# A change to a kernel

A Trainium2 kernel in raw Bass. Each change is traced through the code before it is run; then its result is given, and at the end why.

## The inputs

From the reference program:

~~~python
D_MODEL = 1024
BATCH = 1
SEQ = 128
DEPTH = 2
DEC_BATCH = 1
DEC_SEQ = 256
PAST_LEN = 128
GRID_W = 64
N_MIXERS = 2
N_LAYERS_A = (DEPTH + 1) // 2
N_LAYERS_B = DEPTH // 2
HD_A = 64
H_A = D_MODEL // (2 * HD_A)
H_B = 16
HD_B = D_MODEL // H_B
NA_KH = 8
NA_KW = 16
ROPE_BASE = 10000.0
N_GROUPS = 4
EXP_PER_GROUP = 8
N_EXPERTS = N_GROUPS * EXP_PER_GROUP
TOP_K = 2
D_EXPERT = 512
MOE_BLOCK = 128
Q_BLOCK = 128
LN_EPS = 1e-5
DEEPNORM_ALPHA = (2.0 * DEPTH) ** 0.25
DEEPNORM_BETA = (8.0 * DEPTH) ** -0.25
kernel_name = 'hybrid_diffattn_natten_hmoe_prefix_step'
_drawn_inputs = setup_inputs
def setup_inputs(seed: int = 0) -> dict:
    key = jax.random.key(seed)
    ks = jax.random.split(key, 26)
    f32 = jnp.float32
    D = D_MODEL
    def nrm(k, shape, scale):
        return jax.random.normal(k, shape, f32) * scale
    return {
        'x_prompt': nrm(ks[0], (BATCH, SEQ, D), 1.0),
        'x_sample': nrm(ks[1], (DEC_BATCH, DEC_SEQ, D), 1.0),
        'cache_a_k': nrm(ks[2], (DEC_BATCH, N_LAYERS_A, PAST_LEN, 2 * H_A, HD_A), 1.0),
        'cache_a_v': nrm(ks[3], (DEC_BATCH, N_LAYERS_A, PAST_LEN, H_A, 2 * HD_A), 1.0),
        'cache_b_k': nrm(ks[4], (DEC_BATCH, N_LAYERS_B, PAST_LEN, H_B, HD_B), 1.0),
        'cache_b_v': nrm(ks[5], (DEC_BATCH, N_LAYERS_B, PAST_LEN, H_B, HD_B), 1.0),
        'c': nrm(ks[6], (DEC_BATCH, D), 1.0),
        'c_ctx': nrm(ks[7], (D,), 1.0),
        'w_ada': nrm(ks[8], (DEPTH, D, 6 * D), 0.5 * D ** -0.5),
        'b_ada': nrm(ks[9], (DEPTH, 6 * D), 0.02),
        'ln_g': 1.0 + nrm(ks[10], (DEPTH, 2, D), 0.02),
        'ln_b': nrm(ks[11], (DEPTH, 2, D), 0.02),
        'w_qkv_a': nrm(ks[12], (N_LAYERS_A, D, 3 * D), D ** -0.5),
        'lam_a': nrm(ks[13], (N_LAYERS_A, 4, HD_A), 0.1),
        'subln_a': 1.0 + nrm(ks[14], (N_LAYERS_A, 2 * HD_A), 0.02),
        'w_o_a': nrm(ks[15], (N_LAYERS_A, D, D), DEEPNORM_BETA * D ** -0.5),
        'w_qkv_b': nrm(ks[16], (N_LAYERS_B, D, 3 * D), D ** -0.5),
        'rpb_b': nrm(ks[17], (N_LAYERS_B, H_B, 2 * NA_KH - 1, 2 * NA_KW - 1), 0.02),
        'w_o_b': nrm(ks[18], (N_LAYERS_B, D, D), DEEPNORM_BETA * D ** -0.5),
        'w_rg': nrm(ks[19], (DEPTH, D, N_GROUPS), D ** -0.5),
        'b_rg': nrm(ks[20], (DEPTH, N_GROUPS), 0.01),
        'w_re': nrm(ks[21], (DEPTH, D, N_EXPERTS), D ** -0.5),
        'b_re': nrm(ks[22], (DEPTH, N_EXPERTS), 0.01),
        'w_gate': nrm(ks[23], (DEPTH, N_EXPERTS, D, D_EXPERT), D ** -0.5),
        'w_up': nrm(ks[24], (DEPTH, N_EXPERTS, D, D_EXPERT), D ** -0.5),
        'w_down': nrm(ks[25], (DEPTH, N_EXPERTS, D_EXPERT, D), DEEPNORM_BETA * D_EXPERT ** -0.5),
    }
def setup_inputs(seed=0):
    import zlib
    import numpy as np
    out = dict(_drawn_inputs(seed))
    spreads = {}
    factors = {'cache_b_k': 6.238,
     'cache_b_v': 5.197,
     'lam_a': 8.0,
     'subln_a': 31.501,
     'rpb_b': 200.0,
     'b_rg': 54.463,
     'b_re': 64.0}
    for name, (base, spread) in spreads.items():
        noise = np.random.default_rng([zlib.crc32(name.encode()), seed]).standard_normal(out[name].shape)
        drawn = base * np.exp(spread * noise) if base else spread * noise
        out[name] = jnp.asarray(drawn.astype(out[name].dtype))
    for name, factor in factors.items():
        out[name] = (out[name] * factor).astype(out[name].dtype)
    return out
~~~

## The kernel

This version passes the check below. Parts that the changes do not touch are left out, as marked.

~~~python
from contextlib import ExitStack
import math
import numpy as np
import concourse.bass as bass
from concourse import mybir
P = 128
D = 1024
KD = D // P
NT = 3
LAYERS = 2
HEADS = 16
HD = 64
# ... lines 13 to 20 left out
G = 4
BLK = P // G
FW = DE // G
W = 2 * FW
WD = D // G
NB = (NT * P * TOPK + NE * (BLK - 1)) // BLK
NBX = NB + 2
RING = 6
BASE = (RING, 0, 2 * RING)
# ... lines 30 to 50 left out
NTHR = NT * P // BLK
N_CUM = NE + BUFS
C_ID, C_POS, C_TRI, C_ONE, C_IOTA, C_TOK, C_ROPE, C_WIN, C_BASE, C_LOW, C_THR, C_SPARE, C_SKIP, C_PIECE, C_SEL, C_PAR, C_ZERO = np.cumsum(
# ... lines 54 to 62 left out
def constants():
# ... lines 64 to 66 left out
    c[:, C_POS:C_POS + P] = p[None, :] % BLK
# ... lines 68 to 82 left out
    c[:, C_THR:C_THR + NTHR] = BLK * np.arange(NTHR)[None, :]
# ... lines 84 to 86 left out
    c[:, C_SPARE] = TOPK * NT * P + 1 + p % BLK
    c[:, C_SKIP] = 2.0 * NT * P * (p % BLK)
    c[:, C_PIECE] = p // BLK
    for j in range(G):
        c[j, C_SEL + j * BLK:C_SEL + j * BLK + 2] = 1.0
    return c
def backbone_kernel(nc, x_prompt, x_sample, cache_a_k, cache_a_v, cache_b_k, cache_b_v, c, c_ctx,
# ... lines 94 to 97 left out
    with ctx:
        def sb(name, shape, dt=F32):
            return ctx.enter_context(nc.sbuf_tensor(name, shape, dt))
# ... lines 101 to 103 left out
        def sem(name):
            return ctx.enter_context(nc.semaphore(name))
        def sem2(name):
            return [sem(f"{name}_{l}") for l in range(LAYERS)]
        cst = sb("cst", [P, C_ZERO])
        x = sb("x", [P, NT, D])
        modb = sb("modb", [P, 4, D])
        wr = sb("wr", [P, LAYERS, KD, NG + NE])
        br = sb("br", [P, LAYERS, NG + NE])
        condr = sb("condr", [P, 2, KD])
        cond = sb("cond", [P, KD, BLK])
        modT = sb("modT", [P, 2, 2, KD])
        lnc = sb("lnc", [P, 2, KD])
        nmr = sb("nmr", [P, NT])
        lamb = sb("lamb", [P, 4 * HD])
        lam = sb("lam", [P, 4])
        negm = sb("negm", [P, 2, 2])
        most = sb("most", [P, 4])
        sums = sb("sums", [P, 2, 2, PAIRS])
        sqs = sb("sqs", [P, 2, 4])
        hvar = sb("hvar", [P, 4])
        hrs = sb("hrs", [P, 2, 4])
        htmp = sb("htmp", [P, 4])
        hpol = sb("hpol", [P, 4])
        subc = sb("subc", [P, KD])
        rsum = sb("rsum", [P, 2 * HEADS])
        st = sb("st", [P, 4, 6])
        mv = sb("mv", [P, NT, 2])
        var = sb("var", [P, 8])
        newt = sb("newt", [P, 8])
        rstd = sb("rstd", [P, 8])
        gatew = sb("gatew", [P, 2, NT])
        sloti = sb("sloti", [P, 2 * NT], I32)
        tokf = sb("tokf", [P, NBX + 8])
        gatef = sb("gatef", [P, NBX + 8])
# ... lines 139 to 144 stand in the diff
        qkv, hT, qT, kT, kctx, vctx, o = overlay([
            ("qkv", [P, NT, 3 * D], F32), ("hT", [P, KD, NT * P], F32), ("qT", [P, KD, NT * P], F32),
            ("kT", [P, KD, 4 * P], F32), ("kctx", [P, D], F32), ("vctx", [P, D], F32), ("o", [P, NT, D], F32)])
        sb("large_region", [P, 2 * RING * CH])
        rope, t1 = overlay([("rope", [P, 4, 512], F32), ("t1", [P, D], F32)])
        (btab,) = overlay([("btab", [P, HEADS * BM * GRID_W], F32)])
        yo, xg, place, tokens, xs, gt, _, mst, mbias, sg, hp, hm = overlay([
            ("yo", [P, 2, WD], F32), ("xg", [P, LANES, WD], F32),
            ("place", [P, NT * P], F32), ("tokens", [P, NT * P], F32), ("xs", [P, KD, BLK], F32), ("gt", [P, 2, WD], F32),
            ("small_gap", [P, 3136 - ((LANES + 4) * WD + KD * BLK + 2 * NT * P)], F32), ("mst", [P, 2, 512], F32),
            ("mbias", [G, 2, 512], F32), ("sg", [P, FW], F32), ("hp", [P, FW], F32), ("hm", [P, G, BLK], F32)])
        sb("small_region", [P, 6144])
        hTf = hT[:, :, :].rearrange("p k n -> p (k n)")
        prob = [hTf[:, 768 * i:768 * (i + 1)].rearrange("p (h n) -> p h n", h=2) for i in range(2)]
# ... lines 159 to 164 stand in the diff
        def tile_ps(t):
            return ps_t[:, 1024 * t:1024 * (t + 1)]
        def acc_at(j, t):
            return (j, t * WD) if t < 2 else (4 + j // 2, j % 2 * WD)
        def acc_tile(t):
            if t < 2:
                return ps[:, 0:G, t * WD:(t + 1) * WD]
            return ps[:, G:G + 2, :].rearrange("p b (j w) -> p (b j) w", w=WD)
        ident = cst[:, C_ID:C_ID + P]
        ones = cst[:, C_ONE:C_ONE + P]
        tri = cst[:, C_TRI:C_TRI + P]
        mdram = nc.dram_tensor("mdram", (LAYERS, 2, 6 * D), F32).ap()
        xmod = nc.dram_tensor("xmod", (NT * P, D), F32).ap()
        bpad = nc.dram_tensor("bpad", (2, HEADS * BM, BREP, P), F32).ap()
        ld_small = sem("ld_small")
        ld_x, ld_wr, cond_zero, lnc_ld = sem("ld_x"), sem("ld_wr"), sem("cond_zero"), sem("lnc_ld")
        st_land = [sem(f"st_land{i}") for i in range(RING)]
# ... lines 182 to 188 stand in the diff
        lam_rdy = sem("lam_rdy")
        pad_done, x2_done = sem("pad_done"), sem("x2_done")
        gt_ld, x2_added = sem("gt_ld"), sem("x2_added")
        bias_ld = sem("bias_ld")
        ld_cond = sem("ld_cond")
        out_done = sem("out_done")
        ctx_ld = sem2("ctx_ld")
        h_rdy, hT_ps, hT_rdy = sem2("h_rdy"), sem2("hT_ps"), sem2("hT_rdy")
        qkv_done, qkv_ev = sem2("qkv_done"), sem2("qkv_ev")
        wo_done = sem2("wo_done")
        roped = sem("roped")
# ... lines 200 to 204 left out
        rt_pe, rt_dve, rt_act = sem2("rt_pe"), sem2("rt_dve"), sem("rt_act")
        tab_rdy, tok_rdy, rt_free = sem("tab_rdy"), sem("tok_rdy"), sem("rt_free")
        lg_rdy, sel_rdy, key_rdy, key_ps = sem("lg_rdy"), sem("sel_rdy"), sem("key_rdy"), sem("key_ps")
        moe_land = [[sem(f"moe_land{l}_{i}") for i in range(RING)] for l in range(LAYERS)]
        gu_used, dn_used = sem2("gu_used"), sem2("dn_used")
        idx_rdy = sem2("idx_rdy")
        gath = [[sem(f"gath{l}_{i}") for i in range(LANES)] for l in range(LAYERS)]
        xs_rdy, sg_rdy, hm_rdy = sem2("xs_rdy"), sem2("sg_rdy"), sem2("hm_rdy")
        yo_rdy, y_added, y_third = sem2("yo_rdy"), sem2("y_added"), sem2("y_third")
        pe_steps = sem("pe_steps")
        pool_steps, sp_steps = sem("pool_steps"), sem("sp_steps")
        sq_done, sq_rdy, hn_rdy = sem("sq_done"), sem("sq_rdy"), sem("hn_rdy")
        x_rdy, nmr_rdy = sem2("x_rdy"), sem("nmr_rdy")
        h_last, y_out = sem("h_last"), sem("y_out")
        QKV_A = KD
        WO0 = [QKV_A + 12 + 4 * KD]
        ADA1 = WO0[0] + WO_N
        QKV_B = ADA1 + KD
        WO0.append(QKV_B + 12)
        MOE0 = [QKV_B, WO0[1] + WO_N]
        def qkv_chunk(l, c):
            return QKV_B + c if l else QKV_A + 3 * c + 2 * max(c - 8, 0)
        def ada_chunk(i, k):
# ... lines 228 to 242 stand in the diff
        UNITS = NT * PAIRS
        ADA_BANK = (6, 6, 7, 6, 7, 1)
        def wait_chunk(eng, n):
            eng.wait_ge(st_land[n % RING], 16 * (n // RING + 1))
        def table(eng, col, lo, hi):
            return eng.value_load(tabi[0:1, bass.ds(col, 1)] if not isinstance(col, int) else tabi[0:1, col:col + 1],
                                  min_val=lo, max_val=hi)
        def wait_apart(eng, step, s, value):
            eng.wait_ge(s, value)
            eng.sem_inc(step, 1)
        def taken(l, s, start):
            return (gu_used[l], start * 2 + (s // 2 + 1)) if s < GU else (dn_used[l], start * 2 + (s - GU + 1))
        def read_up(b):
            return b * 2 + 4
        block = ctx.enter_context(nc.Block())
        @block.sync
        def _(sp):
            def load_ada(i, k):
# ... lines 261 to 267 stand in the diff
                    .then_inc(st_land[n % RING], 16)
            for k in range(KD):
                load_ada(0, k)
            for l in range(LAYERS):
                wq = w_qkv[l].rearrange("a (k p) n -> p (a k) n", k=KD)
                for cidx in range(12):
                    n = qkv_chunk(l, cidx)
                    g, ck = cidx // 4, cidx % 4
                    sp.wait_ge(st_free, n + 1)
                    if l and cidx < RING:
                        wait_apart(sp, sp_steps, *taken(0, n % RING, n_all))
                    sp.dma_start(raw[:, n % RING, :].rearrange("p (k n) -> p k n", k=2),
                                 wq[:, 2 * ck:2 * ck + 2, g * D:(g + 1) * D]).then_inc(st_land[n % RING], 16)
# ... lines 281 to 284 left out
                for c in range(WO_N):
                    n = WO0[l] + c
                    sp.wait_ge(st_free, n + 1)
                    sp.dma_start(raw[:, n % RING, :].rearrange("p (k n) -> p k n", k=2),
                                 wo[:, 2 * c:2 * c + 2, :]).then_inc(st_land[n % RING], 16)
# ... lines 290 to 292 left out
                def load(i, e, base, freed):
                    landed = i * 16
                    for s in range(RING):
                        if freed is None:
                            last = MOE0[l] - 1 - (MOE0[l] - 1 - s) % RING if i == 1 else MOE0[l] - 1 - (KD if l == 0 else 0)
                            sp.wait_ge(st_free, RING + last + 1)
# ... lines 299 to 325 left out
                with sp.Fori(BUFS, n_load) as i:
                    load(i, table(sp, T_LIST + i, 0, NE - 1), table(sp, T_BASE + i, 0, 2 * RING),
                         table(sp, T_FREE + i, 0, NB))
                landed = n_load * 16
                for s in range(RING):
                    wait_apart(sp, sp_steps, moe_land[l][s], landed)
                for s in range(RING):
                    sp.sem_inc(moe_land[l][s], 16 * (LEAST - 2))
# ... lines 334 to 339 left out
        def _(pool):
# ... lines 341 to 348 left out
            def rows(l, cnd, vec):
                return mdram[l, cnd:cnd + 1, vec * D:(vec + 1) * D].to_broadcast([P, D])
            def load_mod(l, stage):
                for cnd in range(2):
                    for i, vec in enumerate((3 * stage + 1, 3 * stage)):
                        pool.dma_start(modb[:, 2 * cnd + i, :], rows(l, cnd, vec)).then_inc(mod_ld, 16)
            def load_gates(l):
                for cnd in range(2):
                    pool.dma_start(lnb[:, cnd, :], rows(l, cnd, 2)).then_inc(lnb_ld, 16)
            def load_gate_pieces(l):
                for cnd in range(2):
                    for j in range(G):
                        pool.dma_start(gt[j * BLK:(j + 1) * BLK, cnd, :],
                                       mdram[l, cnd:cnd + 1, 5 * D + j * WD:5 * D + (j + 1) * WD].to_broadcast([BLK, WD]))\
# ... lines 363 to 366 left out
            def chain(ins):
                pool.drain()
                return ins
            for l in range(LAYERS):
                ck, cv = ((cache_a_k, cache_a_v), (cache_b_k, cache_b_v))[l]
                if l == 0:
                    pool.wait_ge(st_free, RING + KD)
                pool.dma_start(kctx[:, :], ck[0, 0].rearrange("t h d -> t (h d)")).then_inc(ctx_ld[l], 16)
# ... lines 375 to 379 left out
                    pool.wait_ge(mblk_saved[1], 96)
                    for hf in range(2):
                        for qh in range(BREP):
                            src = bass.AP(tensor=bpad.tensor, offset=hf * HEADS * BM * BREP * P + 63 - 8 * qh,
                                          ap=[[P - 1, 8], [BREP * P, HEADS * BM], [1, GRID_W]])
                            q0 = 64 * hf + 8 * qh
                            pool.dma_start(btab[q0:q0 + 8, :].rearrange("p (a n) -> p a n", n=GRID_W), src)                                .then_inc(bias_ld, 16)
                nk, nv = ((new_a_k, new_a_v), (new_b_k, new_b_v))[l]
                pool.wait_ge(qkv_ev[l], 6)
                pool.dma_start(nk[0, 0].rearrange("t h d -> t (h d)"), qkv[:, 0, D:2 * D]).then_inc(out_done, 16)
# ... lines 390 to 395 stand in the diff
                def head_norm(q):
                    t, half = q // 2, q % 2
                    s0, ss, r = sums[:, t % 2, 0, 4 * half:4 * half + 4], sqs[:, half, :], hrs[:, half, :]
                    pool.wait_ge(exp_done[l], 4 * q + 4)
                    chain(pool.tensor_scalar(hvar[:, :], s0, EPS, None, ALU.mult))
                    chain(pool.tensor_tensor(hvar[:, :], hvar[:, :], s0, ALU.mult))
                    pool.wait_ge(sq_rdy, q + 1)
                    if q >= 2:
                        pool.wait_ge(o_ev[l], q - 1)
                    chain(pool.tensor_tensor(hvar[:, :], hvar[:, :], ss, ALU.add))
# ... lines 406 to 417 left out
                    pool.sem_inc(hn_rdy, 1)
# ... lines 419 to 429 left out
                load_affine(l, 0, modb)
# ... lines 431 to 433 left out
                def gather(b, lane):
# ... lines 435 to 438 left out
                    pool.indirect_dma_start(out=xg[:, lane, :], out_offset=None,
                                            in_=xmod.rearrange("r (j w) -> (r j) w", j=G),
                                            in_offset=bass.IndirectOffsetOnAxis(ap=at, axis=0),
                                            bounds_check=G * NT * P - 1, oob_is_err=False)\
# ... lines 443 to 453 left out
                load_affine(l, 1, modb)
# ... lines 455 to 469 left out
        def _(act):
            small = 0
            def load(dst, src):
                nonlocal small
# ... lines 474 to 477 left out
            act.dma_start(cst[:, :], consts[:, 0:C_ZERO]).then_inc(ld_x, 16)
# ... lines 479 to 482 left out
            act.activation(cond[:, :, 0:2].rearrange("p k c -> p c k"), condr[:, :, :], ACT.Silu).then_inc(cond_rdy, 1)
# ... lines 484 to 486 left out
            def take_ada(i):
                act.wait_ge(st_free, RING + ada_chunk(i, KD - 1) + 1)
                if i == 2 or i == 5:
                    act.wait_ge(mt_ps, 1 + i // 5)
                if i > 2:
                    act.wait_ge(mblk_saved[i % 2], 32 * ((i - 1) // 2))
                act.activation(mst[:, i % 2, :], ps[:, ADA_BANK[i], :], ACT.Copy).then_inc(mblk_ev, 1)
                if i:
                    act.wait_ge(mblk_ev, i + 1)
                    lo = (i % 3) * CH
                    for c in range(2):
                        act.dma_start(mdram[i // 3, c, lo:lo + CH].rearrange("(j n) -> j n", j=G), mst[c:P:BLK, i % 2, :])\
                            .then_inc(mblk_saved[i % 2], 16)
                if i == 3:
                    for r, w in enumerate((ln_g, ln_b)):
                        act.dma_start(mst[2 + r:2 * BLK:BLK, 1, :], w[0, 1].rearrange("(j n) -> j n", j=2)).then_inc(lnc_ld, 16)
# ... lines 503 to 505 left out
            take_ada(0)
# ... lines 507 to 524 left out
                                   ACT.Copy).then_inc(ready, 1)
            for l in range(LAYERS):
                if l:
                    for t in range(NT):
                        act.wait_ge(hT_ps[l], t + 1)
                        for k in range(KD // 2 if t else KD):
                            take_h(t, k).then_inc(hp_act, 1)
                for g in range(3):
                    for t in range(NT):
                        if t < NT - 1:
                            act.wait_ge(qkv_done[l], 2 * g + t + 1)
# ... lines 536 to 545 stand in the diff
                def exps(u):
                    t = u // PAIRS
                    n = keys[t]
                    e = prob[u % 2]
                    act.wait_ge(negm_rdy[l], u + 1)
                    if u >= 2:
                        act.wait_ge(pT_done[l], u - 1)
                    for h in range(2):
                        ins = act.activation(e[:, h, 0:n], ps[:, 2 * (u % 2) + h, 0:n], ACT.Exp,
                                             bias=negm[:, u % 2, h:h + 1], accum_out=sums[:, t % 2, h, u % PAIRS:u % PAIRS + 1])
                    ins.then_inc(exp_done[l], 1)
# ... lines 557 to 588 left out
                if l == 0:
                    take_ada(5)
# ... lines 591 to 598 left out
                if l == 0:
                    act.wait_ge(nmr_rdy, 1)
                    for t in range(2):
                        act.activation(x[:, t, :].rearrange("p (j w) -> p j w", j=G), acc_tile(t), ACT.Identity,
                                       bias=nmr[:, t:t + 1], scale=rstd[:, t:t + 1])\
                            .then_inc(h_rdy[1], 1)
        @block.tensor
        def _(pe):
            mm = nc.tensor.matmul
            pe.sem_inc(st_free, RING)
            for l in range(LAYERS):
                pe.sem_inc(gu_used[l], 2)
# ... lines 611 to 629 stand in the diff
                return a[:, k * P:(k + 1) * P]
            def transpose_tiles(src, ready, done, rows=by_stride, tiles=range(NT), least=NT):
                for t in tiles:
                    pe.wait_ge(ready, min(t + 1, least))
                    for k in range(KD):
                        ins = nc.tensor.transpose(tile_ps(t)[:, k * P:(k + 1) * P], rows(src(t), k), ident)
                    ins.then_inc(done, 1)
            def project(lhs, nk, k0, slot, last, tile_done):
                for kk in range(nk):
                    k = k0 + kk
                    for t in range(NT):
                        for hf in range(2):
                            ins = mm(ps[:, 2 * t + hf, :], lhs[:, k, t * P:(t + 1) * P],
                                     raw[:, slot, kk * D + hf * 512:kk * D + (hf + 1) * 512],
# ... lines 644 to 646 left out
                ins.then_inc(st_free, 1)
# ... lines 648 to 658 left out
            pe.wait_ge(mblk_ev, 1)
            turn_mod(0, 7)
            for l in range(LAYERS):
# ... lines 662 to 664 left out
                else:
                    pe.wait_ge(mblk_ev, 6)
                    pe.wait_ge(h_rdy[l], 2)
                    transpose_tiles(lambda t: x[:, t, :], h_rdy[l], hT_ps[l], by_run, range(2))
                    pe.wait_ge(h_last, 1)
                    transpose_tiles(lambda t: x[:, t, :], h_rdy[l], hT_ps[l], by_run, (2,), 2)
                    pe.wait_ge(hp_act, 3 * KD)
                    pe.wait_ge(hp_dve, 2 * KD)
                for g in range(3):
                    if g:
                        pe.wait_ge(qkv_ev[l], 3 * g)
                    for ck in range(4):
                        n = qkv_chunk(l, 4 * g + ck)
# ... lines 678 to 685 stand in the diff
                    pe.wait_ge(roped, 4)
                    pe.wait_ge(mblk_ev, 5)
                pe.wait_ge(qkv_ev[l], 9)
                pe.wait_ge(ctx_ld[l], 32)
                for j in range(PAIRS):
                    bq, bk = 4 + 2 * (j % 2), 5 + 2 * (j % 2)
                    if j >= 2:
                        pe.wait_ge(qT_ev[l], j - 1)
                        pe.wait_ge(kT_ev[l], j - 1)
                    for t in range(NT):
# ... lines 696 to 709 left out
                def scores(u):
# ... lines 711 to 713 left out
                    for h in range(2):
                        ins = mm(ps[:, 2 * (u % 2) + h, 0:keys[t]],
# ... lines 716 to 728 left out
                def attend(u):
# ... lines 730 to 733 left out
                    if l == 0:
                        if u % 4 == 0 and u >= 8:
                            pe.wait_ge(o_ev[l], u // 4 - 1)
                        for i in range(nk):
                            ins = mm(tile_ps(3)[:, lo:lo + P], probT[u % 2][:, 0, i * P:(i + 1) * P], values(t, i, lo, lo + P),
                                     start=(i == 0), stop=(i == nk - 1))
                    else:
                        if u >= 2:
                            pe.wait_ge(o_ev[l], u - 1)
                        for i in range(nk):
                            for h in range(2):
                                ins = mm(ps[HD * h:HD * (h + 1), 6 + u % 2, 0:P], values(t, i, lo + HD * h, lo + HD * (h + 1)),
# ... lines 746 to 756 left out
                if l == 0:
                    pe.wait_ge(mblk_ev, 4)
# ... lines 759 to 765 left out
                def wo_tile(t):
                    for c in range(WO_N):
# ... lines 768 to 770 left out
                        for kk in range(2):
                            k = 2 * c + kk
                            for hf in range(2):
                                ins = mm(ps[:, 2 * t + hf, :], oT[:, k, t * P:(t + 1) * P],
                                         raw[:, n % RING, kk * D + hf * 512:kk * D + (hf + 1) * 512],
                                         start=(k == 0), stop=(k == KD - 1))
                        if t == NT - 1:
                            ins.then_inc(st_free, 1)
# ... lines 779 to 790 left out
                def logits(t):
                    pe.wait_ge(xT_rdy[l], t + 1)
                    for k in range(KD):
                        if t == NT - 1 and k == KD // 2:
                            pe.wait_ge(xT_rdy[l], NT + 1)
                        ins = mm(ps[:, 6 if t else 7, t * w36:(t + 1) * w36], qT[:, k, t * P:(t + 1) * P], wr[:, l, k, :],
# ... lines 797 to 817 left out
                for t in range(NT):
                    mm(ps[0:NE, 5, 0:1], a_all[:, t, :], ones[:, 0:1], start=(t == 0), stop=(t == NT - 1))
                for t in range(NT):
                    ins = mm(ps[0:1, 5, 64:64 + NE], ones[:, 0:1], a_all[:, t, :], start=(t == 0), stop=(t == NT - 1))
                ins.then_inc(rt_pe[l], 1)
                def running(t):
                    for i in range(t + 1):
                        mm(ps[:, 7, t * NE:(t + 1) * NE], tri if i == t else ones, a_all[:, i, :],
# ... lines 826 to 829 left out
                mm(ps[0:NE, 3, P:P + NE], ones[0:1, 0:NE], rt[0:1, 1400:1400 + NE], start=True, stop=True)
                mm(ps[0:NE, 3, P + NE:P + NE + 1], rt[0:1, 1400:1400 + NE], ones[0:1, 0:1], start=True, stop=True)\
# ... lines 832 to 835 left out
                mm(ps[0:NE, 4, 0:2], rt[0:NE, 1440:1440 + NE], rt[0:NE, 600:602], start=True, stop=True)
                mm(ps[:, 6, 256:257], ones[0:NE, :], rt[0:NE, 601:602], start=True, stop=True)
                mm(ps[:, 3, 0:NE], rt[0:NE, 640:768], rt[0:NE, 1440:1440 + NE], start=True, stop=True).then_inc(rt_pe[l], 1)
                waves(7, 8)
                pe.wait_ge(rt_dve[l], 4)
                mm(ps[0:1, 6, T_LIST:T_LIST + NE], cst[0:NE, C_TOK:C_TOK + 1], rt[0:NE, 800:832], start=True, stop=True)
                mm(ps[0:1, 6, T_CUM:T_CUM + N_CUM], rt[0:NE, 600:601], rt[0:NE, 2304:2304 + N_CUM], start=True, stop=True)
                mm(ps[0:1, 6, T_NBLK:T_NBLK + 1], rt[0:NE, 600:601], ones[0:NE, 0:1], start=True, stop=True)\
                    .then_inc(rt_pe[l], 1)
                for i in range(2 * NT):
                    pe.wait_ge(rt_dve[l], 5 + i)
                    ins = mm(ps[:, 7, 64:64 + NBX], rt[:, 2400 + i * P:2400 + (i + 1) * P],
                             rt[:, 3200 + i * NBX:3200 + (i + 1) * NBX], start=(i == 0), stop=(i == 2 * NT - 1))
                ins.then_inc(rt_pe[l], 1)
                if l == 0:
                    pe.wait_ge(mblk_ev, 6)
                pe.wait_ge(yo_rdy[l], 1)
                pe.sem_inc(y_added[l], 1)
                pe.wait_ge(mod_used, l + 1)
                for j in range(G):
                    mm(ps[:, j, :].rearrange("p (t w) -> p t w", t=2), ident, x[:, 0:2, j * WD:(j + 1) * WD],
                       start=True, stop=False)
                for bank in range(G, 2 * NT):
                    mm(ps[:, bank, :], place[:, 0:P], cst[:, 0:512], start=True, stop=False)
                pe.wait_ge(rt_dve[l], 11)
                for i in range(2 * NT):
                    ins = mm(ps[:, 7, 0:NBX], rt[:, 2400 + i * P:2400 + (i + 1) * P],
# ... lines 863 to 869 left out
                def add_block(b, last=False):
                    wait_apart(pe, pe_steps, y_added[l], b + 1)
                    pe.wait_ge(yo_rdy[l], b + 1)
                    for n, step in enumerate((((0, 2), (1, 0), (2, 2), (3, 0)), ((0, 0), (1, 1), (2, 0), (3, 1)),
# ... lines 874 to 876 left out
                        for j, t in step:
                            bank, at = acc_at(j, t)
                            ins = mm(ps[:, bank, at:at + WD], place[j * BLK:(j + 1) * BLK, t * P:(t + 1) * P],
                                     yo[j * BLK:(j + 1) * BLK, min(t, 1), :], start=False,
# ... lines 881 to 884 left out
                def gate_up(b, slot, landed):
                    pe.wait_ge(xs_rdy[l], b + 1)
                    for half in range(2):
# ... lines 888 to 890 left out
                        for kk in range(4):
                            k = 4 * half + kk
                            for j in range(G):
                                ins = mm(ps[j * BLK:(j + 1) * BLK, 6, 0:W].rearrange("p (a f n) -> p a f n", a=2, f=G),
                                         xs[:, k, :],
                                         w[:, :, kk * DE:(kk + 1) * DE].rearrange("p a (f j n) -> p a f j n", f=G, j=G)
                                         [:, :, :, j, :], start=(k == 0), stop=(k == KD - 1))
                        ins.then_inc(gu_used[l], 1)
                def down(b, slot, landed):
                    pe.wait_ge(hm_rdy[l], b + 1)
                    for c in range(2):
                        pe.wait_ge(moe_land[l][GU + c], landed)
                        for q in range(2):
                            for j in range(G):
                                ins = mm(ps[j * BLK:(j + 1) * BLK, 7, 0:WD], hm[:, 2 * c + q, :],
# ... lines 906 to 923 left out
                for bank in range(G, 2 * NT):
                    ins = mm(ps[:, bank, :], ident, x[:, 2, (bank - G) * 512:(bank - G + 1) * 512], start=False, stop=False)
                ins.then_inc(x2_added, 1)
                pe.wait_ge(x2_added, l + 1)
                with pe.Fori(0, n_duo) as duo:
                    for turn in range(2):
                        expert(n_trip * BUFS + duo * 2 + turn, turn)
                add_block(table(pe, T_NALL, 24, NB + LEAST - 2), True)
        @block.vector
        def _(dve):
            v = nc.vector
            def chain(ins):
# ... lines 936 to 941 stand in the diff
                v.tensor_scalar(modT[:, 1, :, :].rearrange("p c (h k) -> p c h k", h=2), mt[:, 1, 0:2], 1.0, None, ALU.add)
                dve.drain()
            def take_h(t, k):
                c = min(t, 1)
                v.tensor_scalar(hT[:, k, t * P:(t + 1) * P], tile_ps(t)[:, k * P:(k + 1) * P], modT[:, 1, c, k:k + 1],
                                modT[:, 0, c, k:k + 1], ALU.mult, ALU.add).then_inc(hp_dve, 1)
            dve.wait_ge(mt_ps, 1)
            take_mod(7)
            dve.sem_inc(mt_rdy, 1)
            for k in range(KD):
# ... lines 952 to 970 left out
            def fold(l, stage):
                dve.wait_ge(lnb_ld, 128 * l + 64)
                dve.wait_ge(mod_ld, 64 * (l + 1))
                for sc in (0, 2):
                    chain(v.scalar_tensor_tensor(t1[:, :], modb[:, sc, :], 1.0, lnb[:, 3, :], ALU.add, ALU.mult))
                    v.tensor_tensor(modb[:, sc + 1, :], t1[:, :], modb[:, sc + 1, :], ALU.add)
                    chain(v.scalar_tensor_tensor(modb[:, sc, :], modb[:, sc, :], 1.0, lnb[:, 2, :], ALU.add, ALU.mult))
            def layer_norm_rows(l):
                dve.wait_ge(lnb_ld, 128 * l + 64)
                for t in range(NT):
# ... lines 981 to 983 left out
                    else:
                        dve.wait_ge(st_free, RING + MOE0[l] - (KD if l == 0 else 0))
# ... lines 986 to 989 left out
                    dve.drain()
# ... lines 991 to 994 left out
                    chain(v.scalar_tensor_tensor(t1[:, :], x[:, t, :], mv[:, t, 0:1], modb[:, sc, :], ALU.subtract, ALU.mult))
                    v.scalar_tensor_tensor(o[:, t, :], t1[:, :], r, modb[:, sc + 1, :], ALU.mult, ALU.add)\
                        .then_inc(xm_rdy[l], 1)
                    dve.drain()
# ... lines 999 to 1001 left out
                dve.sem_inc(mod_used, 1)
# ... lines 1003 to 1012 left out
            def measure(t):
                parts = [ps[:, j, t * WD:(t + 1) * WD] for j in range(G)] if t < 2 else [ps[:, G + i, :] for i in range(2)]
                for i, part in enumerate(parts):
                    v.bn_stats(st[:, i, :], part)
                dve.drain()
                chain(v.bn_aggr(mv[:, t, :], st[:, 0:len(parts), :].rearrange("p a b -> p (a b)")))
            def in_pieces(row):
                return row.rearrange("p (j w) -> p j w", j=G)
            def finish(t):
                chain(v.scalar_tensor_tensor(in_pieces(t1[:, :]), acc_tile(t), mv[:, t, 0:1], in_pieces(modb[:, 2, :]),
                                             ALU.subtract, ALU.mult))
                v.scalar_tensor_tensor(x[:, t, :], t1[:, :], rstd[:, t:t + 1], modb[:, 3, :], ALU.mult, ALU.add)\
                    .then_inc(x_rdy[1], 1)
                dve.drain()
# ... lines 1027 to 1032 stand in the diff
                                .rearrange("p h a b j -> p (h a) b j")
                            tb = C_ROPE + (t - 1) * 64
                            cosb = cst[:, tb:tb + 32].unsqueeze(1).to_broadcast([P, HEADS, 32])\
                                .rearrange("p h (a j) -> p h a j", a=2)
                            sinb = cst[:, tb + 32:tb + 64].unsqueeze(1).to_broadcast([P, HEADS, 32])\
                                .rearrange("p h (a j) -> p h a j", a=2)
                            x1, x2 = (hv[:, :, b, :].rearrange("p (h a) j -> p h a j", a=2) for b in range(2))
                            tmp = [rope[:, i, :].rearrange("p (h a j) -> p h a j", h=HEADS, a=2) for i in range(4)]
                            v.tensor_tensor(tmp[0], x1, cosb, ALU.mult)
                            v.tensor_tensor(tmp[1], x2, sinb, ALU.mult)
                            v.tensor_tensor(tmp[2], x2, cosb, ALU.mult)
                            chain(v.tensor_tensor(tmp[3], x1, sinb, ALU.mult))
# ... lines 1045 to 1050 stand in the diff
                        part = btab[:, f * 512:(f + 1) * 512].rearrange("p (a n) -> p a n", n=GRID_W)
                        v.tensor_tensor(part, part, cst[:, C_WIN:C_WIN + GRID_W].unsqueeze(1).to_broadcast([P, 8, GRID_W]),
                                        ALU.add)
                    dve.drain()
                for j in range(PAIRS):
                    dve.wait_ge(qk_ps[l], 2 * j + 2)
                    v.tensor_copy(kT[:, j, :], ps[:, 5 + 2 * (j % 2), :]).then_inc(kT_ev[l], 1)
                def maxima(u):
                    t, j = u // PAIRS, u % PAIRS
                    n = keys[t]
                    sc = ps[:, 2 * (u % 2):2 * (u % 2) + 2, :]
# ... lines 1062 to 1071 left out
                    dve.drain()
# ... lines 1073 to 1086 left out
                def take_o(q):
# ... lines 1088 to 1099 left out
                    dve.drain()
                    dve.sem_inc(o_ev[l], 1)
                    if half:
                        dve.sem_inc(o_rdy[l], 1)
# ... lines 1104 to 1150 left out
                for t in range(NT):
                    v.tensor_scalar(tokens[:, t * P:(t + 1) * P], cst[:, C_IOTA:C_IOTA + P], float(t * P), None, ALU.add)
# ... lines 1153 to 1155 left out
                dve.drain()
                dve.sem_inc(yo_rdy[l], 1)
# ... lines 1158 to 1164 left out
                iota = cst[:, C_IOTA:C_IOTA + P]
# ... lines 1166 to 1169 left out
                def first_max(vals, n, mx, one):
                    tmp = col(288, NT * n).rearrange("p (t n) -> p t n", t=NT)
                    low = cst[:, C_LOW:C_LOW + n].unsqueeze(1).to_broadcast([P, NT, n])
# ... lines 1173 to 1226 left out
                chain(v.tensor_scalar(rt[0:NE, 608:608 + NTHR], cst[0:NE, C_THR:C_THR + NTHR], cnt, None, ALU.is_lt))
                chain(v.tensor_reduce(rt[0:NE, 600:601], rt[0:NE, 608:608 + NTHR], AX, ALU.add))
                v.tensor_copy(rt[0:NE, 601:602], rt[0:NE, 608:609])
                v.tensor_scalar(rt[0:NE, 640:768], cst[0:NE, C_ONE:C_ONE + P], rt[0:NE, 600:601], None, ALU.mult)
# ... lines 1231 to 1233 left out
                dve.sem_inc(rt_dve[l], 1)
# ... lines 1235 to 1246 left out
                dve.drain()
                dve.sem_inc(rt_dve[l], 1)
                sp_ = col(928, 96).rearrange("p (t e) -> p t e", t=NT)
                chain(v.tensor_copy(sp_, ps[:, 7, 0:96].rearrange("p (t e) -> p t e", t=NT)))
                chain(v.tensor_scalar(col(768, NE), ps[:, 3, 0:NE], float(BLK), None, ALU.mult))
# ... lines 1252 to 1257 left out
                v.tensor_single_scalar(si[:, 0:6], sloti[:, :], BLK.bit_length() - 1, op=ALU.arith_shift_right)
                chain(v.tensor_single_scalar(si[:, 6:12], sloti[:, :], BLK - 1, op=ALU.bitwise_and))
# ... lines 1260 to 1262 left out
                for k in range(TOPK):
                    v.tensor_scalar(rowf.rearrange("p (t k) -> p t k", k=TOPK)[:, :, k], cst[:, C_TOK:C_TOK + NT],
                                    1.0 + k * NT * P, None, ALU.add)
                dve.drain()
                for i in range(2 * NT):
                    v.tensor_scalar(col(2400 + i * P, P), cst[:, C_POS:C_POS + P], sf[:, 6 + i:7 + i], None, ALU.is_equal)
# ... lines 1269 to 1277 left out
                chain(v.scalar_tensor_tensor(tok, empty, cst[:, C_SKIP:C_SKIP + 1], tokf[:, 0:NBX], ALU.mult, ALU.add))
                chain(v.tensor_scalar(tok, tok, 0.0, float(G), ALU.max, ALU.mult))
                v.tensor_scalar(toki[:, 0:NBX], tok, cst[:, C_PIECE:C_PIECE + 1], None, ALU.add).then_inc(tok_rdy, 1)
                v.scalar_tensor_tensor(a_slot, a_slot, 0.0, col(1700, 2 * NT).unsqueeze(2).to_broadcast([P, 2 * NT, NBX]),
                                       ALU.is_gt, ALU.mult).then_inc(rt_dve[l], 1)
                count, third, rest, spare, more, turned = (one_row(a, 1) for a in range(2045, 2051))
                di = one_row(2044, 1).bitcast(I32)
                dummies, cum, paired, tail = (one_row(a, N_CUM) for a in (1500, 1600, 1640, 1680))
                chain(v.tensor_scalar(count, ps[0:1, 6, 256:257], float(LEAST), None, ALU.max))
                chain(v.tensor_scalar(di, count, 43.0, None, ALU.mult))
                v.tensor_tensor(spare, count, ps[0:1, 6, 256:257], ALU.subtract)
# ... lines 1289 to 1291 left out
                chain(v.scalar_tensor_tensor(rest, third, -float(BUFS), count, ALU.mult, ALU.add))
# ... lines 1293 to 1302 left out
                chain(v.tensor_scalar(paired, cst[0:1, C_PAR:C_PAR + N_CUM], rest, float(BASE[0]), ALU.is_equal, ALU.mult))
                chain(v.tensor_tensor(paired, paired, cst[0:1, C_BASE:C_BASE + N_CUM], ALU.subtract))
                chain(v.tensor_tensor(paired, paired, tail, ALU.mult))
                v.tensor_tensor(tabi[:, T_BASE:T_TRIO], paired, cst[0:1, C_BASE:C_BASE + N_CUM], ALU.add)
# ... lines 1307 to 1315 left out
                dve.drain()
                dve.sem_inc(tab_rdy, 1)
# ... lines 1318 to 1325 left out
                dve.drain()
                dve.sem_inc(rt_free, 1)
# ... lines 1328 to 1344 left out
                def body(b, lane, lanes, turn):
                    hidden(b)
                    take_x(b + 1, (lane + 1) % lanes, turn + (lane + 1) // lanes)
                    if isinstance(b, int) and b == 0:
                        dve.wait_ge(gt_ld, 32 * G * (l + 1))
# ... lines 1350 to 1353 left out
                for lane in range(LANES):
                    body(lane, lane, LANES, 0)
                    if lane == 0:
                        dve.wait_ge(lnb_ld, 128 * l + 96)
                        chain(centre_rows(NT - 1, modb))
                    if lane == 1:
                        spread_rows(NT - 1, modb).then_inc(x2_done, 1)
                        dve.drain()
# ... lines 1362 to 1370 left out
                dve.drain()
                dve.sem_inc(xs_rdy[l], LEAST - 3)
                dve.sem_inc(hm_rdy[l], LEAST - 2)
                dve.wait_ge(y_added[l], n_blk + 2)
                chain(v.memset(place[:, :], 0.0))
                dve.sem_inc(yo_rdy[l], LEAST - 2)
# ... lines 1377 to 1379 left out
                if l == 0:
# ... lines 1381 to 1392 left out
                    for t in range(NT):
                        scale_rows(t, modb)
                        dve.sem_inc(x_rdy[l], 1)
# ... lines 1396 to 1425 left out
~~~

## The check

Each version is built for the chip and then run in the instruction-level simulator with its race detector on. The run must end, and the outputs must be finite and agree with the reference within bounds. A version can fail by a data race, a semaphore race, a deadlock, NaN or inf, wrong values, a read of memory that it has not written, or a refusal by the build. The simulator fills memory that was never written with NaN and refuses most reads of bytes that still belong to an earlier tile.

## Change 1, to the kernel above

~~~diff
--- before.py
+++ after.py
@@ -139,6 +139,7 @@
         toki = sb("toki", [P, NBX + 8], I32)
         idx = sb("idx", [P, LANES], I32)
         tabi = sb("tabi", [1, T_N], I32)
+        one_col = sb("one_col", [P, 2, BLK])
         (ring,) = overlay([("ring", [P, BUFS * RING, CH], F32)])
         raw = ring[:, 0:RING, :]
         sb("raw_region", [P, RING * CH])
@@ -159,6 +160,7 @@
         probT = [hTf[:, 768 * (2 + i):768 * (3 + i)].rearrange("p (h n) -> p h n", h=2) for i in range(2)]
         oT = qT
         lnb = kT[:, :, :].rearrange("p k n -> p (k n)").rearrange("p (v d) -> p v d", v=4)
+        acc = modb[:, :, :].rearrange("p (c v) d -> p c (v d)", c=2)
         rt = kT[:, :, :].rearrange("p k n -> p (k n)")
         ps_t = ctx.enter_context(nc.psum_tensor("ps", [P, 8 * 512], F32))
         ps = ps_t[:, :].rearrange("p (b n) -> p b n", b=8)
@@ -182,7 +184,7 @@
         st_free = sem("st_free")
         cond_rdy = sem("cond_rdy")
         mt_ps, mt_rdy, hp_act, hp_dve = sem("mt_ps"), sem("mt_rdy"), sem("hp_act"), sem("hp_dve")
-        mbias_ld = sem("mbias_ld")
+        mbias_ld, ada_dve = sem("mbias_ld"), sem("ada_dve")
         mblk_saved = [sem(f"mblk_saved{i}") for i in range(2)]
         mblk_ev = sem("mblk_ev")
         mod_ld, mod_used, lnb_ld = sem("mod_ld"), sem("mod_used"), sem("lnb_ld")
@@ -228,15 +230,16 @@
             if i == 0:
                 return k
             if i < 3:
-                a = (i - 1) * KD + k
-                return qkv_chunk(0, a // 2) + 1 + a % 2
+                return qkv_chunk(0, k) + 3 - i
             if i < 5:
-                a = (i - 3) * KD + k
-                return qkv_chunk(0, 8 + a // 4) + 1 + a % 4
+                return qkv_chunk(0, 8 + k // 2) + 1 + 2 * (4 - i) + k % 2
             return ADA1 + k
         def waves_of(c):
-            first, count = (2 * c, 2) if c < 8 else (4 * c - 16, 4)
-            return [(1 + a // KD, a % KD) for a in range(first, first + count)]
+            if c < 8:
+                return [(2, c), (1, c)]
+            return [(i, 2 * (c - 8) + a) for i in (4, 3) for a in range(2)]
+        SUMMED = [(2, k) for k in range(KD)] + [(4, k) for k in range(2, KD)]
+        MBIAS = (16, 48, 48, 80, 80, 96)
         w_qkv, w_o = [w_qkv_a, w_qkv_b], [w_o_a, w_o_b]
         keys = [P, 3 * P, 3 * P]
         key0 = [0, P, P]
@@ -261,7 +264,7 @@
                 n = ada_chunk(i, k)
                 lo = (i % 3) * CH
                 sp.wait_ge(st_free, n + 1)
-                if k == 0:
+                if k == (2 if i else 0):
                     sp.dma_start(mbias[:, i % 2, :], b_ada[i // 3, lo:lo + CH].rearrange("(j n) -> j n", j=G))\
                         .then_inc(mbias_ld, 16)
                 sp.dma_start(raw[:, n % RING, :], w_ada[i // 3].rearrange("(p k) n -> p k n", k=KD)[:, k, lo:lo + CH])\
@@ -390,6 +393,7 @@
                 pool.wait_ge(qkv_ev[l], 9)
                 pool.dma_start(nv[0, 0].rearrange("t h d -> t (h d)"), qkv[:, 0, 2 * D:3 * D]).then_inc(out_done, 16)
                 if l == 0:
+                    pool.wait_ge(st_free, RING + ada_chunk(4, KD - 1) + 1)
                     pool.wait_ge(mblk_saved[0], 32)
                     pool.wait_ge(mblk_saved[1], 32)
                 load_mod(l, 1)
@@ -536,10 +540,9 @@
                         else:
                             act.wait_ge(st_free, RING + qkv_chunk(l, 4 * g + 3) + 1)
                         act.activation(qkv[:, t, g * D:(g + 1) * D], tile_ps(t), ACT.Copy).then_inc(qkv_ev[l], 1)
-                    if l == 0:
-                        take_ada(1 + g)
-                    if l == 0 and g == 2:
-                        take_ada(4)
+                    if l == 0 and g:
+                        take_ada(2 * g - 1)
+                        take_ada(2 * g)
                 for j in range(PAIRS):
                     act.wait_ge(qk_ps[l], 2 * j + 1)
                     act.activation(qT[:, j, :], ps[:, 4 + 2 * (j % 2), 0:NT * P], ACT.Copy, scale=SCALE).then_inc(qT_ev[l], 1)
@@ -611,19 +614,38 @@
                 pe.sem_inc(dn_used[l], 2)
             pe.wait_ge(cond_rdy, 1)
             lo, hi, after = (pe.alloc_register(n) for n in ("block_lo", "block_hi", "block_after"))
+            summed = 0
             def ada_wave(i, k):
-                if k == 2:
-                    pe.wait_ge(mbias_ld, 16 * (i + 1))
+                nonlocal summed
+                n = ada_chunk(i, k)
+                if (i, k) in SUMMED:
+                    pe.wait_ge(ada_dve, SUMMED.index((i, k)) + 1)
+                    if k < KD - 1:
+                        summed += 1
+                        return
+                    for c in range(2):
+                        for j in range(G):
+                            mm(ps[j * BLK:(j + 1) * BLK, ADA_BANK[i], :], one_col[:, c, :], acc[:, c, j * 512:(j + 1) * 512],
+                               start=(i == 2 and c == 0), stop=False)
+                    pe.wait_ge(mbias_ld, MBIAS[i])
+                    for j in range(G):
+                        ins = mm(ps[j * BLK:(j + 1) * BLK, ADA_BANK[i], :], cst[0:G, C_SEL + j * BLK:C_SEL + (j + 1) * BLK],
+                                 mbias[:, i % 2, :], start=False, stop=True)
+                    ins.then_inc(st_free, 1 + summed)
+                    summed = 0
+                    return
+                if k == (KD - 1 if i else 2):
+                    pe.wait_ge(mbias_ld, MBIAS[i])
                 if k == KD - 1:
                     for j in range(G):
                         mm(ps[j * BLK:(j + 1) * BLK, ADA_BANK[i], :], cst[0:G, C_SEL + j * BLK:C_SEL + (j + 1) * BLK],
                            mbias[:, i % 2, :], start=False, stop=False)
-                n = ada_chunk(i, k)
                 wait_chunk(pe, n)
                 for j in range(G):
                     ins = mm(ps[j * BLK:(j + 1) * BLK, ADA_BANK[i], :], cond[:, k, :],
                              raw[:, n % RING, j * 512:(j + 1) * 512], start=(k == 0), stop=(k == KD - 1))
-                ins.then_inc(st_free, 1)
+                ins.then_inc(st_free, 1 + summed)
+                summed = 0
             def by_stride(a, k):
                 return a.rearrange("p (c k) -> p k c", k=KD)[:, k, :]
             def by_run(a, k):
@@ -678,8 +700,8 @@
                         wait_chunk(pe, n)
                         project(hT, 2, 2 * ck, n % RING, ck == 3, qkv_done[l])
                         if l == 0:
-                            if g == 2 and ck in (0, 2):
-                                pe.wait_ge(mblk_ev, 2 + ck // 2)
+                            if g == 2 and ck == 0:
+                                pe.wait_ge(mblk_ev, 3)
                             for i, kk in waves_of(4 * g + ck):
                                 ada_wave(i, kk)
                 if l == 0:
@@ -936,6 +958,20 @@
                 dve.drain()
                 return ins
             v.memset(cond[:, :, :], 0.0).then_inc(cond_zero, 1)
+            chain(v.memset(one_col[:, :, :], 0.0))
+            for cnd in range(2):
+                v.memset(one_col[:, cnd, cnd:cnd + 1], 1.0)
+            def add_ada(i, k):
+                n = ada_chunk(i, k)
+                wait_chunk(dve, n)
+                for cnd in range(2):
+                    w, by, to = raw[:, n % RING, :], cond[:, k, cnd:cnd + 1], acc[:, cnd, :]
+                    if k == (0 if i == 2 else 2):
+                        ins = v.tensor_scalar(to, w, by, None, ALU.mult)
+                    else:
+                        ins = v.scalar_tensor_tensor(to, w, by, to, ALU.mult, ALU.add)
+                ins.then_inc(ada_dve, 1)
+                dve.drain()
             def take_mod(bank):
                 mt = ps[:, bank, :].rearrange("p (k v h c) -> p v c h k", k=4, v=2, h=2)
                 v.tensor_copy(modT[:, 0, :, :].rearrange("p c (h k) -> p c h k", h=2), mt[:, 0, 0:2])
@@ -1027,6 +1063,8 @@
             for l in range(LAYERS):
                 if l == 0:
                     for g in range(2):
+                        for a in range(4 * g, 4 * g + 4):
+                            add_ada(2, a)
                         dve.wait_ge(qkv_ev[l], 3 * (g + 1))
                         for t in range(1, NT):
                             hv = qkv[:, t, g * D:(g + 1) * D].rearrange("p (h a b j) -> p h a b j", a=2, b=2, j=16)\
@@ -1045,6 +1083,9 @@
                             v.tensor_tensor(x1, tmp[0], tmp[1], ALU.subtract)
                             v.tensor_tensor(x2, tmp[2], tmp[3], ALU.add).then_inc(roped, 1)
                             dve.drain()
+                    dve.wait_ge(st_free, RING + ada_chunk(2, KD - 1) + 1)
+                    for a in range(2, KD):
+                        add_ada(4, a)
                 else:
                     dve.wait_ge(bias_ld, 32 * BREP)
                     for f in range(12):
~~~

### Trace

1. The diff, hunk by hunk.
   - Adds SBUF `one_col` [P,2,BLK].
   - Adds `acc`, a view of `modb` as [P,2,2048].
   - Adds semaphore `ada_dve`.
   - Reorders `ada_chunk`/`waves_of`; adds `SUMMED` (14 entries) and `MBIAS`.
   - Moves the `mbias` load to k==2 for i>0.
   - Pool gets a `st_free` wait before `load_mod(l, 1)`.
   - ACT takes blocks 1,2 after g=1 and 3,4 after g=2.
   - PE `ada_wave` gets a summed branch, deferred `st_free` increments and new bias waits.
   - PE's `mblk_ev` wait becomes 3 at c=8.
   - DVE fills `one_col` and gains `add_ada`, called for (2,0..7) and (4,2..7).

2. Do chunk numbers agree with the order of waves? `qkv_chunk(0,c)` is 8+3c for c<8, then 32, 37, 42, 47. Block 2 gets 9+3k and block 1 gets 10+3k, matching `[(2, c), (1, c)]`. For c=8: (4,0)=33, (4,1)=34, (3,0)=35, (3,1)=36. For c=11: (4,6)=48, (4,7)=49, (3,6)=50, (3,7)=51, and WO0[0] is 52. There is no gap or overlap. The SP lines that loop over the waves are left out.

3. Does `st_free` still equal 6+n+1 where it is used?
   - c=0: project 8 adds 1 (total 15). (2,0) sets summed=1 and returns. (1,0) adds 2 (17), so chunks 0..10 are counted.
   - c=7: project 29 gives 36. (2,7) has summed=0 and adds 1, giving 37. (1,7) gives 38.
   - c=9: project 37 gives 44, (4,2) and (4,3) make summed=2, (3,2) adds 3 (47), (3,3) 48.
   - c=11: project 47 gives 54, (4,6) is deferred, (4,7) adds 2 (56), (3,7) gives 58.
   
   `summed` is zero at every project, so ACT's evacuation waits of 24 and 36 mean the same as before. An increment is never early, only late.

4. Can SP overwrite a slot that DVE still reads? Chunk 15 replaces chunk 9 after `st_free` 16. Chunk 9 is counted only by (1,0), after PE passed `wait_ge(ada_dve, 1)`, attached to DVE's second read of the slot. DVE itself did `wait_chunk(dve, n)`. The chain from landing to reuse is complete, and each slot has its own landing semaphore. In the other direction, chunk 10 needs `st_free` 11, long met, so the delay starves nothing. At c=9 chunk 40 needs 41, while the total before (3,2) is 44.

5. Can DVE and PE wait on each other? DVE does (2,0..3), then waits `qkv_ev` 3. PE needs those four in g=0, and ACT evacuates g=0 without any block first. DVE ropes K's predecessor, does (2,4..7), waits 6 and ropes again. PE needs `qkv_ev` 6 before g=2; ACT reaches it without DVE's second rope. DVE then waits `st_free` 6+30+1=37, reached at (2,7). PE waits `ada_dve` 9 at c=9, needing chunk 38, whose issue wants 39; PE has 44 there. No cycle appears.

6. `mbias` slots. Block 2's load (slot 0) rides on chunk 15, `st_free` 16, after (0,7). Block 4's rides on chunk 38 with 39, so chunks 0..32 are consumed and (2,7)=30 has read slot 0. Block 3's rides on chunk 40 with 41, after (1,7)=31. A load at k=0 of block 4 would have needed only 34; k==2 avoids it. Block 5 comes after block 3.

7. Two bias DMAs share `mbias_ld`. The Trainium skill's DMA page warns that partial completions can fill a shared count. The waits are 48 when exactly 16+32 has been issued, and 80 when 80 has been issued; the next pair cannot be issued until PE has passed. Block 5's 96 is likewise the full total. Only full totals are awaited, so the warning does not bite.

8. PSUM. Bank 7 for block 2 is first written at c=7, `start` at c==0 on each of four quadrants, then c==1 accumulates, then the bias with `stop=True`. For block 4, (4,0) opens with `start=(k == 0)`, (4,1) adds, and (4,7) adds with `start` false because i is 4. Block 3 uses bank 6 between, and project uses banks 0..5. Before (4,0), `pe.wait_ge(mblk_ev, 3)` covers ACT's reads of bank 6 (block 1) and bank 7 (block 2). ACT's takes need 38 and 37, both already met at c=7. Block 1 in bank 6 follows `mblk_ev` 1.

9. Arithmetic. `one_col[:, c, :]` has ones only in column c, so the matmul puts the partition sum of `acc[:, c]` on row c of each quadrant. `acc` holds sum over k of `cond[p,k,c]*w`. Block 2 starts by overwriting at k=0 and block 4 at k=2, with k 0 and 1 on PE. The k set is complete and none is doubled. Zero rows elsewhere match the old zero columns of `cond`.

10. Operands and DVE neighbours. `w`, `to` and the [P,1] scalar are SBUF fp32 from partition 0. The next read of `to` follows `dve.drain()`. `cond` from ACT is ordered through PE's block 0 and DVE's `mt_ps` wait. `one_col` is zeroed, drained, then its ones written; many drains precede `ada_dve` 8. The cnd=0 write lacks its own increment, but it precedes the signalled one on a strict FIFO engine, and the two ropes end the same way.

11. Is `acc` shared safely with `modb`? Block 4's first overwrite waits 37, signalled by the last matmul of (2,7), which follows all reads of `acc`. Pool's first printed writer, `load_mod(0, 1)`, waits 6+49+1=56, reached at (4,7), after all reads there. Pool's earlier `ctx_ld` loads precede that wait, so PE is not blocked by it. `load_mod` needs blocks 1 and 2 saved, covered by the two 32 waits.

12. `mst`: blocks are still taken in the order 1,2,3,4; block 3 waits `mblk_saved[1]` 32 and block 4 waits `[0]` 32.

13. Space. The three ring regions take 147456 bytes, `small_region` 24576, `x` 12288, `modb` 16384, `wr` and `br` 2592: 203296 of about 212,800. `cst` and the small tensors take most of the rest; `T_N` and some column counts are left out, so no total can be formed. Growth is 256 bytes. `then_inc(st_free, 1 + summed)` puts 2 or 3 on a matmul; the Trainium skill's overview says compute semaphores go by 1, as against 16 for DMA, while `sem_inc(st_free, RING)` shows larger steps on a queue instruction. Whether a matmul's completion update refuses 3 is not settled by the printed lines.

14. Weighing. No ordering, count or value fault was found. The riskiest new access is DVE's reuse of `modb` as `acc`, closed by the waits of 37 on DVE and 56 on Pool. The remaining doubts are the unsummed SBUF total and the matmul increment above 1, both build matters. The forecast is a pass.

Verdict before the run: it passes the check (chance of passing: 82 in 100).

### Result

The version passed the check. It also gave the right result on a Trainium2 chip.

## Why change 1 passed

A near version failed with a semaphore race:

~~~text
SemaphoreRace: SP (I-82) waits for semaphore $111 st_free >= 15, which can be met by PE (I-2170) (incremented it to 15) and also by PE (I-2177) (incremented it to 17): on hardware the wait may pass after either.
~~~

From that version to this one:

~~~diff
--- before.py
+++ after.py
@@ -231,12 +231,12 @@
                 return k
             if i < 3:
-                return qkv_chunk(0, k) + i
+                return qkv_chunk(0, k) + 3 - i
             if i < 5:
-                return qkv_chunk(0, 8 + k // 2) + 1 + 2 * (i - 3) + k % 2
+                return qkv_chunk(0, 8 + k // 2) + 1 + 2 * (4 - i) + k % 2
             return ADA1 + k
         def waves_of(c):
             if c < 8:
-                return [(1, c), (2, c)]
-            return [(i, 2 * (c - 8) + a) for i in (3, 4) for a in range(2)]
+                return [(2, c), (1, c)]
+            return [(i, 2 * (c - 8) + a) for i in (4, 3) for a in range(2)]
         SUMMED = [(2, k) for k in range(KD)] + [(4, k) for k in range(2, KD)]
         MBIAS = (16, 48, 48, 80, 80, 96)
@@ -265,5 +265,5 @@
                 lo = (i % 3) * CH
                 sp.wait_ge(st_free, n + 1)
-                if k == (2 if 0 < i < 5 else 0):
+                if k == (2 if i else 0):
                     sp.dma_start(mbias[:, i % 2, :], b_ada[i // 3, lo:lo + CH].rearrange("(j n) -> j n", j=G))\
                         .then_inc(mbias_ld, 16)
@@ -615,10 +615,12 @@
             pe.wait_ge(cond_rdy, 1)
             lo, hi, after = (pe.alloc_register(n) for n in ("block_lo", "block_hi", "block_after"))
+            summed = 0
             def ada_wave(i, k):
+                nonlocal summed
                 n = ada_chunk(i, k)
                 if (i, k) in SUMMED:
                     pe.wait_ge(ada_dve, SUMMED.index((i, k)) + 1)
                     if k < KD - 1:
-                        pe.sem_inc(st_free, 1)
+                        summed += 1
                         return
                     for c in range(2):
@@ -630,5 +632,6 @@
                         ins = mm(ps[j * BLK:(j + 1) * BLK, ADA_BANK[i], :], cst[0:G, C_SEL + j * BLK:C_SEL + (j + 1) * BLK],
                                  mbias[:, i % 2, :], start=False, stop=True)
-                    ins.then_inc(st_free, 1)
+                    ins.then_inc(st_free, 1 + summed)
+                    summed = 0
                     return
                 if k == (KD - 1 if i else 2):
@@ -642,5 +645,6 @@
                     ins = mm(ps[j * BLK:(j + 1) * BLK, ADA_BANK[i], :], cond[:, k, :],
                              raw[:, n % RING, j * 512:(j + 1) * 512], start=(k == 0), stop=(k == KD - 1))
-                ins.then_inc(st_free, 1)
+                ins.then_inc(st_free, 1 + summed)
+                summed = 0
             def by_stride(a, k):
                 return a.rearrange("p (c k) -> p k c", k=KD)[:, k, :]
~~~

The likeliest place to break is the freeing of ring slots that DVE has read, since PE reports them on `st_free` without a matmul of its own. The version adds them to a later matmul: `summed += 1`, then `ins.then_inc(st_free, 1 + summed)`. Putting block 2 before 1 and block 4 before 3 gives every deferred count a following matmul before the next `project`.

The near version wrote `pe.sem_inc(st_free, 1)` there, after `(1, c)`. By its code the total is 15 after the last matmul of project chunk 8, 16 after the matmuls of (1,0), and 17 after the standalone increment for (2,0). SP's wait for 15 guards chunk 14, which reuses chunk 8's slot. I-2170 is thus likely the project matmul and I-2177 likely the `sem_inc`; the message names no kinds.

The deciding rule is on the PSUM skill page: a sequencer instruction waits only for dispatch of earlier engine instructions, while an increment attached to a matmul fires at its completion. A standalone increment could therefore supply a count while earlier matmuls still read their slots. With all these counts on matmuls, which complete in program order, 15 can come only from chunk 8's, and (1,0) then lifts it to 17.

The trace in hindsight. Step 4 holds: chunk 9 "is counted only by (1,0), after PE passed `wait_ge(ada_dve, 1)`", so DVE's reads are ordered before reuse. Step 3's totals recount correctly (15, 17, 44, 47, 56, 58), but neither step says why the increment is safe on a matmul and not on an unordered standalone `sem_inc`, which is the near version's fault. Steps 2, 11 and 13 lean on left-out lines and say so, step 11 by "first printed writer". The result settles step 13's two doubts: the space fits, and increments of 2 and 3 on a matmul work in the simulator and on the chip, although the overview page gives 1 for compute semaphores.

To carry over. When a change makes PE report another engine's slot release on a counter that its matmuls also raise, check that each added count is attached to a matmul completion, or is otherwise ordered after each wait that does not count it or after the increments which that wait counts; a standalone sequencer increment that can fire while earlier matmuls run has no such order by itself.
